# A change to a kernel

A Trainium2 kernel in Tile. Each change is traced through the code before it is run; then its result is given, and at the end why.

## The inputs

From the reference program:

~~~python
D_MODEL = 2048
BATCH = 1
SEQ = 512
DEPTH = 1
HEAD_DIM = 128
MIX_WIDTH = D_MODEL
A_HEADS = MIX_WIDTH // (2 * HEAD_DIM)
B_HEADS = MIX_WIDTH // (2 * HEAD_DIM)
A_WIDTH = A_HEADS * HEAD_DIM
B_WIDTH = B_HEADS * HEAD_DIM
DIFF_DIM = HEAD_DIM // 2
IN_WIDTH = 3 * A_WIDTH + 3 * B_WIDTH
DILATED_CONFIGS = ((128, 1), (512, 4), (2048, 16))
ROPE_THETA = 500000.0
ROPE_FRACTION = 4
D_FF = ((-(-8 * D_MODEL // 3) + 255) // 256) * 256
Q_BLOCK = 128
RMS_EPS = 1e-6
SUBLN_EPS = 1e-5
NEG_INF = -1e30
kernel_name = 'hybrid_dilated_diff_attn_encoder_block'
_drawn_inputs = setup_inputs
def setup_inputs(seed: int = 0) -> dict:
    key = jax.random.key(seed)
    ks = jax.random.split(key, 11)
    f32 = jnp.float32
    def dense(k, shape):
        return jax.random.normal(k, shape, f32) * (shape[-2] ** -0.5)
    def gain(k, shape):
        return 1.0 + 0.02 * jax.random.normal(k, shape, f32)
    return {
        'x': jax.random.normal(ks[0], (BATCH, SEQ, D_MODEL), f32),
        'norm_attn': gain(ks[1], (DEPTH, D_MODEL)),
        'w_in': dense(ks[2], (DEPTH, D_MODEL, IN_WIDTH)),
        'lambda_qk': 0.1 * jax.random.normal(ks[3], (DEPTH, 4, DIFF_DIM), f32),
        'subln': gain(ks[4], (DEPTH, 2 * DIFF_DIM)),
        'w_out': dense(ks[5], (DEPTH, MIX_WIDTH, D_MODEL)),
        'norm_ffn': gain(ks[6], (DEPTH, D_MODEL)),
        'w_gate': dense(ks[7], (DEPTH, D_MODEL, D_FF)),
        'w_up': dense(ks[8], (DEPTH, D_MODEL, D_FF)),
        'w_down': dense(ks[9], (DEPTH, D_FF, D_MODEL)),
        'norm_final': gain(ks[10], (D_MODEL,)),
    }
def setup_inputs(seed=0):
    import zlib
    import numpy as np
    out = dict(_drawn_inputs(seed))
    spreads = {}
    factors = {'norm_attn': 2.67,
     'lambda_qk': 8.0,
     'subln': 5.097,
     'norm_ffn': 4.218,
     'norm_final': 2.864}
    for name, (base, spread) in spreads.items():
        noise = np.random.default_rng([zlib.crc32(name.encode()), seed]).standard_normal(out[name].shape)
        drawn = base * np.exp(spread * noise) if base else spread * noise
        out[name] = __import__('jax').numpy.asarray(drawn.astype(out[name].dtype))
    for name, factor in factors.items():
        out[name] = (out[name] * factor).astype(out[name].dtype)
    return out
~~~

## The kernel

This version passes the check below.

~~~python
import math
from contextlib import ExitStack
import numpy as np
import concourse.bass as bass
import concourse.tile as tile
from concourse import mybir
from concourse._compat import with_exitstack
F32 = mybir.dt.float32
F32R = mybir.dt.float32r
I32 = mybir.dt.int32
AF = mybir.ActivationFunctionType
OP = mybir.AluOpType
AX = mybir.AxisListType
P = 128
S = 512
D = 2048
KT = D // P
NT = S // P
H = 8
HD = 128
FF = 5632
NF = FF // P
CF = 4
NCH = NF // CF
HC = (NCH - 1) // 2
NP = KT // 2
LAST_OUT = 4 * 8 + 2 * H * 6 - 1
EPS = 1e-6
SUB_EPS = 1e-5
LAM_INIT = 0.8 - 0.6 * math.exp(0.0)
MAGIC = 0x5F3759DF
SWAP_A = [(i + 16) % 32 for i in range(32)]
SWAP_B = [(i + 8) % 16 for i in range(16)] + list(range(16, 32))
A_STEPS = "r0,p0,r1,p1,,,s0,,s1,,s2,t0,s3,t1,,t2,o0,t3,,,o1"
B_LAST = "r0,p0,r1,p1,p2,,,s0,,s1,,s2,t0,s3,t1,,t2,o0,t3,,o1,,n0,,,,n1"
WARM = 10
B_STEPS = "r0,p0,r1,p1,p2,,,s0,,s1,,s2,t0,s3,t1,,t2,o0,t3,,,o1,,,n0,,,,,,n1"
@with_exitstack
def encoder_block(ctx: ExitStack, tc: tile.TileContext, io):
    nc = tc.nc
    pe, act, dve, pool = nc.tensor, nc.scalar, nc.vector, nc.gpsimd
    ctx.enter_context(tc.manual_schedule(engines={mybir.EngineType.PE}))
    def enter(name, bufs, **kw):
        return ctx.enter_context(tc.tile_pool(name=name, bufs=bufs, **kw))
    const = enter("const", 1)
    tiny = enter("tiny", 6)
    wst = enter("wst", 3)
    wsh = enter("wsh", 3)
    wsl = enter("wsl", 3)
    psum = enter("psum", 8, space=bass.MemoryType.PSUM)
    work = enter("work", 4, side="right")
    def stage(name, bufs, side="left"):
        return tc.alloc_tile_pool(name=name, bufs=bufs, side=side, reuse_waits="tile")
    bigx = stage("bigx", KT)
    half = stage("half", 16, "right")
    early = stage("early", 1, "right")
    biga = stage("biga", KT, "right")
    pools = {}
    def bank():
        return psum.tile([P, 512], F32, name="bank")
    def a_tile(dt=F32R):
        return biga.tile([P, 1024], dt, name="at")
    def x_tile(dt=F32R):
        return bigx.tile([P, 1024], dt, name="xt")
    def w_tile():
        return work.tile([P, 512], F32, name="wk")
    def h_tile():
        return half.tile([P, 512], F32, name="hf")
    def y_tile():
        return pools["ys"].tile([P, 512], F32, name="y")
    def c_tile():
        return pools["acts"].tile([P, 1024], F32R, name="ac")
    def small(n):
        return tiny.tile([P, n], F32, name=f"sm{n}")
    order = []
    order += [io["w1"][0, 0, b] for b in range(4)]
    for h in range(2 * H):
        for b in range(2):
            order += [io["w1"][h // 2, 1 + h % 2, 2 * b + i] for i in range(2)]
            if h < 2 * H - 2:
                order.append(io["w1"][h // 2 + 1, 0, 2 * (h % 2) + b])
    for c in range(4):
        order += [io["w2"][c, b] for b in range(8)]
    for p in range(2):
        for g in range(4):
            order += [io["w4"][c, g, b] for c in range(p * HC, (p + 1) * HC) for b in range(2)]
    order += [io["w4"][NCH - 1, g, b] for g in range(4) for b in range(2)]
    ready = []
    state = {"next": 0}
    AHEAD = 1
    def fetch():
        i = len(ready)
        st = wst.tile([P, 1024], F32, name="st")
        if i >= len(order) - 8:
            hi, lo = c_tile(), c_tile()
        else:
            hi = wsh.tile([P, 1024], F32R, name="hi")
            lo = wsl.tile([P, 1024], F32R, name="lo")
        for s in (slice(0, 256), slice(256, 1024)) if i == 0 else (slice(0, 1024),):
            nc.sync.dma_start(st[:, s], order[i][:, s])
            act.copy(hi[:, s], st[:, s])
            dve.tensor_sub(lo[:, s], st[:, s], hi[:, s].bitcast(F32))
            if s.stop == 256:
                load_x(0)
        ready.append((hi, lo))
    def batch():
        i = state["next"]
        state["next"] += 1
        last = LAST_OUT if i <= LAST_OUT else len(order) - 1
        while len(ready) <= min(i + (AHEAD if i else 0), last):
            fetch()
        return ready[i]
    ident = const.tile([P, P], F32, name="ident")
    ga = const.tile([P, KT], F32, name="ga")
    gf = const.tile([P, KT], F32, name="gf")
    xh = []
    def load_x(j):
        if j:
            st = a_tile(F32)
            nc.sync.dma_start(st, io["xT"][j])
        else:
            st = first_x
            nc.sync.dma_start(st[:, 512:], io["xT"][0][:, 512:])
        for i in range(2):
            k = 2 * j + i
            src = st[:, i * 512:(i + 1) * 512]
            t = x_tile()
            act.activation(t[:, :512], src, AF.Copy, scale=ga[:, k:k + 1])
            dve.scalar_tensor_tensor(t[:, 512:], src, ga[:, k:k + 1], t[:, :512].bitcast(F32),
                                     op0=OP.mult, op1=OP.subtract)
            xh.append(t)
    def rsqrt(v, n):
        nh = small(n)
        dve.tensor_scalar_mul(nh, v, -0.5)
        y = small(n)
        dve.tensor_scalar(y.bitcast(I32), v.bitcast(I32), 1, None, op0=OP.logical_shift_right)
        dve.tensor_scalar(y.bitcast(I32), y.bitcast(I32), -1, MAGIC, op0=OP.mult, op1=OP.add)
        for _ in range(3):
            t = small(n)
            if n == 1:
                dve.scalar_tensor_tensor(t, y, nh, y, op0=OP.mult, op1=OP.mult)
            else:
                dve.tensor_mul(t, y, y)
                dve.tensor_mul(t, t, nh)
            y2 = small(n)
            dve.scalar_tensor_tensor(y2, t, 1.5, y, op0=OP.add, op1=OP.mult)
            y = y2
        return y
    def spread(cols, n=NT):
        b = bank()
        for t in range(n):
            pe.transpose(b[:, t * P:(t + 1) * P], cols[:, t:t + 1].to_broadcast([P, P]), ident)
        return b
    def mm3(out, lh, ll, rh, rl, start, stop, **kw):
        pe.matmul(out, lh, rh, start=start, stop=False, **kw)
        pe.matmul(out, lh, rl, start=False, stop=False, **kw)
        pe.matmul(out, ll, rh, start=False, stop=stop, **kw)
    rstd = const.tile([P, NT], F32, name="rstd")
    tabs = {}
    def tables():
        rb = spread(rstd)
        for n in ("ca", "sa", "cb", "sb"):
            rows = 32 if n == "sa" else P
            t = early.tile([P, 512], F32, name=n)
            nc.sync.dma_start(t[:rows], io[n])
            dve.tensor_mul(t[:rows], t[:rows], rb[:rows])
            tabs[n] = t
    def first(b):
        nc.sync.dma_start(ident, io["ident"])
        ssq = const.tile([P, 2 * NT], F32, name="ssq")
        for t in range(NT):
            for j in range(2):
                xt = a_tile(F32)
                nc.sync.dma_start(xt, io["x"][t * P:(t + 1) * P, j * 1024:(j + 1) * 1024])
                act.activation(xt, xt, AF.Square, accum_out=ssq[:, 2 * t + j:2 * t + j + 1])
                yield
                yield
        v = small(NT)
        sv = ssq.rearrange("p (t j) -> p t j", j=2)
        dve.tensor_add(v, sv[:, :, 0], sv[:, :, 1])
        dve.tensor_scalar(v, v, 1.0 / D, EPS, op0=OP.mult, op1=OP.add)
        dve.tensor_copy(rstd, rsqrt(v, NT))
        keep_v(0, b)
        for _ in range(5):
            yield
        tables()
    def unit_v(p):
        b = [bank(), bank()]
        for kb in range(4):
            wh, wl = batch()
            for k4 in range(4):
                k = kb * 4 + k4
                if p == 0 and k % 2 == 0 and k < KT - 2:
                    load_x(k // 2 + 1)
                    if k == 0:
                        fetch()
                ws = slice(k4 * 256, (k4 + 1) * 256)
                for t in range(NT):
                    xs = slice(t * P, (t + 1) * P)
                    mm3(b[t // 2][:, (t % 2) * 256:(t % 2 + 1) * 256],
                        xh[k][:, xs], xh[k][:, 512 + t * P:512 + (t + 1) * P], wh[:, ws], wl[:, ws],
                        start=k == 0 and t % 2 == 0, stop=k == KT - 1, skip_group_check=True)
                yield
        if p == 0:
            side.append(first(b))
        else:
            keep_v(p, b)
    def keep_v(p, b):
        vh, vl = a_tile(), a_tile()
        for t in range(NT):
            src = b[t // 2][:, (t % 2) * 256:(t % 2 + 1) * 256]
            o = slice(t * 256, (t + 1) * 256)
            act.activation(vh[:, o], src, AF.Copy, scale=rstd[:, t:t + 1])
            dve.scalar_tensor_tensor(vl[:, o], src, rstd[:, t:t + 1], vh[:, o].bitcast(F32),
                                     op0=OP.mult, op1=OP.subtract)
        vpair[p] = (vh, vl)
    vpair = {}
    def rope(b, group):
        m, sw = w_tile(), w_tile()
        rows = 32 if group == "a" else P
        dve.tensor_mul(m, b, tabs["c" + group])
        dve.stream_shuffle(sw[:rows], b[:rows], SWAP_A if group == "a" else SWAP_B)
        dve.tensor_mul(sw[:rows], sw[:rows], tabs["s" + group][:rows])
        dve.tensor_add(m[:rows], m[:rows], sw[:rows])
        return m
    def unit_qk(h):
        bq, bk = bank(), bank()
        for kb in range(4):
            wh, wl = batch()
            for k4 in range(4):
                k = kb * 4 + k4
                for j, b in enumerate((bq, bk)):
                    ws = slice(k4 * 256 + j * P, k4 * 256 + (j + 1) * P)
                    mm3(b, wh[:, ws], wl[:, ws], xh[k][:, :512], xh[k][:, 512:],
                        start=k == 0, stop=k == KT - 1)
                yield
        side.append((attend_a if h < H else attend_b)(h, bq, bk))
    def unit_head(h):
        qk = unit_qk(h)
        if h % 2 == 0 and h < 2 * H - 2:
            values_of[0] = unit_v(h // 2 + 1)
        for i in range(KT):
            next(qk)
            yield
            if h < 2 * H - 2 and i % 8 == 7:
                for _ in range(4):
                    next(values_of[0])
                    yield
        for _ in qk:
            pass
        if h % 2 and h < 2 * H - 2:
            for _ in values_of[0]:
                pass
    values_of = {}
    mixes, done = {}, set()
    def transposed(pt, prob, qt):
        b = bank()
        for j in range(NT):
            pe.transpose(b[:, j * P:(j + 1) * P], prob[:, j * P:(j + 1) * P], ident)
        o = slice((qt % 2) * P, (qt % 2 + 1) * P)
        bv = b.rearrange("p (j q) -> p j q", j=NT)
        th = pt[0].rearrange("p (j q) -> p j q", j=NT)[:, :, o]
        tl = pt[1].rearrange("p (j q) -> p j q", j=NT)[:, :, o]
        act.copy(th, bv)
        dve.tensor_sub(tl, bv, th.bitcast(F32))
    def values(h, pt):
        vh, vl = vpair[h // 2]
        b = bank()
        for j in range(NT):
            vs = slice(j * 256 + (h % 2) * P, j * 256 + (h % 2 + 1) * P)
            ps = slice(j * 256, (j + 1) * 256)
            mm3(b[:, :256], vh[:, vs], vl[:, vs], pt[0][:, ps], pt[1][:, ps],
                start=j == 0, stop=j == NT - 1)
        return b
    def attend_a(h, *banks):
        prob, pts, qk, mid = {}, {}, [], {}
        def turned(i):
            mid[i] = rope(banks[i], "a")
        def parts(i):
            t = a_tile()
            act.copy(t[:, :512], mid[i])
            dve.tensor_sub(t[:, 512:], mid[i], t[:, :512].bitcast(F32))
            qk.append(t)
        def scores(qt):
            q, k = qk
            b = bank()
            qs = slice(qt * P, (qt + 1) * P)
            mm3(b, q[:, qs], q[:, 512 + qt * P:512 + (qt + 1) * P], k[:, :512], k[:, 512:],
                start=True, stop=True)
            e = w_tile()
            nmx, den, r = small(1), small(1), small(1)
            o = (NT - 1 - qt) * P
            dve.tensor_tensor_reduce(e, b, bias[:, o:o + 512], -1.0, 3.0e38, OP.add, OP.min, nmx)
            act.activation(e, e, AF.Exp, bias=nmx, scale=-1.0, accum_out=den)
            dve.reciprocal(r, den)
            dve.tensor_scalar_mul(e, e, r)
            prob[qt] = e
        def turn(qt):
            if qt % 2 == 0:
                pts[qt // 2] = (a_tile(), a_tile())
            transposed(pts[qt // 2], prob.pop(qt), qt)
        def out(i):
            b = values(h, pts[i])
            act.copy(mixes[h][:, i * 256:(i + 1) * 256], b[:, :256])
        mixes[h] = h_tile()
        for step in A_STEPS.split(","):
            for a in step.split():
                {"r": turned, "p": parts, "s": scores, "t": turn, "o": out}[a[0]](int(a[1]))
            yield
        done.add(h)
    def attend_b(h, *banks):
        prob, pts, qk, mid = {}, {}, [], {}
        lo, hi = slice(0, 64), slice(64, 128)
        c0, c1 = slice(0, 512), slice(512, 1024)
        def turned(i):
            mid[i] = rope(banks[i], "b")
        def parts(i):
            if i == 0:
                m, q = mid[0], a_tile()
                act.copy(q[lo, c0], m[lo])
                act.copy(q[hi, c1], m[hi])
                dve.tensor_sub(q[hi, c0], m[lo], q[lo, c0].bitcast(F32))
                dve.tensor_sub(q[lo, c1], m[hi], q[hi, c1].bitcast(F32))
                qk.append(q)
            elif i == 1:
                m, kh = mid[1], a_tile()
                act.copy(kh[lo, c0], m[lo])
                act.copy(kh[hi, c1], m[hi])
                act.copy(kh[hi, c0], m[lo])
                act.copy(kh[lo, c1], m[hi])
                qk.append(kh)
            else:
                m, kh, kl = mid[1], qk[1], a_tile()
                dve.tensor_sub(kl[lo, c0], m[lo], kh[lo, c0].bitcast(F32))
                dve.tensor_sub(kl[hi, c1], m[hi], kh[hi, c1].bitcast(F32))
                act.copy(kl[hi, c0], kl[lo, c0].bitcast(F32))
                act.copy(kl[lo, c1], kl[hi, c1].bitcast(F32))
                qk.append(kl)
        def scores(qt):
            q, kh, kl = qk
            e = a_tile(F32)
            nmx, r = small(2), small(1)
            for c in range(2):
                b = bank()
                qs = slice(c * 512 + qt * P, c * 512 + (qt + 1) * P)
                cs = slice(c * 512, (c + 1) * 512)
                pe.matmul(b, q[:, qs], kh[:, cs], start=True, stop=False)
                pe.matmul(b, q[:, qs], kl[:, cs], start=False, stop=True)
                dve.tensor_reduce(nmx[:, c:c + 1], b, axis=AX.X, op=OP.max, negate=True)
                act.activation(e[:, cs], b, AF.Exp, bias=nmx[:, c:c + 1],
                               accum_out=dens[:, 4 * c + qt:4 * c + qt + 1])
            dve.reciprocal(r, dens[:, 4 + qt:5 + qt])
            dve.scalar_tensor_tensor(r, r, nlam, dens[:, qt:qt + 1], op0=OP.mult, op1=OP.mult)
            dve.scalar_tensor_tensor(e[:, :512], e[:, 512:], r, e[:, :512], op0=OP.mult, op1=OP.add)
            prob[qt] = e
        def turn(qt):
            if qt % 2 == 0:
                pts[qt // 2] = (a_tile(), a_tile())
            transposed(pts[qt // 2], prob.pop(qt), qt)
        def out(i):
            b = values(h, pts[i])
            o = slice(i * 256, (i + 1) * 256)
            act.copy(mixes[h][:, o], b[:, :256])
            act.activation(sq[:, o], b[:, :256], AF.Square)
        def norm(i):
            if i == 0:
                b = bank()
                for t in range(NT):
                    pe.matmul(b[:, t:t + 1], sq[:, t * P:(t + 1) * P], ones, start=t == 0, stop=t == NT - 1,
                              skip_group_check=True)
                u, v = small(NT), small(NT)
                dve.scalar_tensor_tensor(u, dens[:, :NT], SUB_EPS, dens[:, :NT], op0=OP.mult, op1=OP.mult)
                dve.scalar_tensor_tensor(v, b[:, :NT], 1.0 / HD, u, op0=OP.mult, op1=OP.add)
                prob["r"] = rsqrt(v, NT)
            else:
                b = spread(prob["r"])
                dve.scalar_tensor_tensor(mixes[h], mixes[h], gsub, b, op0=OP.mult, op1=OP.mult)
        mixes[h] = h_tile()
        sq = w_tile()
        dens = tiny.tile([P, 2 * NT], F32, name="dens")
        for step in (B_STEPS if h < 2 * H - 1 else B_LAST).split(","):
            for a in step.split():
                {"r": turned, "p": parts, "s": scores, "t": turn, "o": out, "n": norm}[a[0]](int(a[1]))
            yield
        done.add(h)
    rest = {}
    ssq2 = const.tile([P, 16], F32, name="ssq2")
    x1t = {}
    def unit_out(c):
        xr = []
        b = [bank() for _ in range(NT)]
        for kb in range(8):
            wh, wl = batch()
            if c == 3 and kb == 4:
                load_gu(0)
            if c == 3 and kb == 7:
                for n in PRODUCTS[:2]:
                    make_gu(0, n)
            if kb == 6:
                for t in range(NT):
                    piece = w_tile()
                    nc.sync.dma_start(piece, io["x"][t * P:(t + 1) * P, c * 512:(c + 1) * 512])
                    xr.append(piece)
            for k2 in range(2):
                k = kb * 2 + k2
                if c == 0:
                    while k not in done:
                        advance()
                    m = mix_tile(k)
                    act.copy(m[:, :512], mixes[k])
                    dve.tensor_sub(m[:, 512:], mixes[k], m[:, :512].bitcast(F32))
                    mixes[k] = m
                m = mixes[k]
                ws = slice(k2 * 512, (k2 + 1) * 512)
                for t in range(NT):
                    mm3(b[t], m[:, t * P:(t + 1) * P], m[:, 512 + t * P:512 + (t + 1) * P], wh[:, ws], wl[:, ws],
                        start=k == 0, stop=k == KT - 1)
                yield
        if c == 0:
            after_attention()
        if c == 3:
            for n in PRODUCTS[2:4]:
                make_gu(0, n)
        for t in range(NT):
            y = y_tile()
            dve.tensor_add(y, b[t], xr[t])
            act.activation(xr[t], y, AF.Square, accum_out=ssq2[:, t * 4 + c:t * 4 + c + 1])
            act.dma_start(x1_kept[t, c], y)
            rest[t, c] = y
        side.append(turn_x(c))
    def place(i, dt=F32):
        return pools["mx"].tile([P, 1024], dt, name=f"m{i}")
    def mix_tile(k):
        if k < 10:
            return place(k, F32R)
        j, i = divmod(k - 10, 3)
        if i == 0:
            mix_tile.last = pools["mx"].tile([P, 7, 512], F32R, name=f"w{j}")
        return mix_tile.last[:, 2 * i:2 * i + 2].rearrange("p a q -> p (a q)")
    def after_attention():
        for p in (biga, early, half):
            p.release()
        pools["ys"] = stage("ys", 5, "right")
        pools["mk"] = stage("mk", 1, "right")
        pools["xa"] = stage("xa", 1, "right")
        pools["rb2"] = pools["mk"].tile([P, 512], F32, name="rb2")
    x1_kept = tc.dram_tile((NT, 4, P, 512), F32, name="x1_kept")
    acts_kept = tc.dram_tile((NF, P, 512), F32, name="acts_kept")
    r2 = const.tile([P, NT], F32, name="r2")
    def turn_x(c):
        for _ in range(3 if c < 3 else 1):
            yield
        for i in range(2 * c, 2 * c + 2):
            raw = pools["mk"].tile([P, 1024], F32, name="raw").rearrange("p (a q) -> p a q", a=4)
            sums = pools["mk"].tile([P, 1024], F32, name="sums").rearrange("p (a q) -> p a q", a=4)
            for j in range(2):
                k = 2 * i + j
                q = k % 4
                b = bank()
                for n, t in enumerate((2, 3, 0, 1) if j == 0 else range(NT)):
                    pe.transpose(b[:, n * P:(n + 1) * P], rest[t, c][:, q * P:(q + 1) * P], ident)
                act.activation(raw[:, 2 * j:2 * j + 2].rearrange("p a q -> p (a q)"), b, AF.Copy,
                               scale=gf[:, k:k + 1])
                yield
            at = (pools["xa"], f"cp{i}") if i < 6 else (pools["mx"], f"w{i - 6}")
            cp = at[0].tile([P, 7, 512], F32R, name=at[1])
            dve.tensor_sub(sums[:, 0::2], raw[:, 1::2], raw[:, 0:1].to_broadcast([P, 2, 256]))
            dve.scalar_tensor_tensor(sums[:, 1], sums[:, 0], -1.0, raw[:, 3], op0=OP.mult, op1=OP.subtract)
            dve.scalar_tensor_tensor(sums[:, 3], sums[:, 1], -1.0, raw[:, 2], op0=OP.mult, op1=OP.subtract)
            for o, src in ((slice(0, 3), raw[:, 1:4]), (slice(3, 7), sums)):
                act.copy(cp[:, o, :256], src)
                dve.tensor_sub(cp[:, o, 256:], src, cp[:, o, :256].bitcast(F32))
            x1t[i] = cp
            yield
        if c == 3:
            v = small(NT)
            dve.tensor_reduce(v, ssq2.rearrange("p (t c) -> p t c", t=NT), axis=AX.X, op=OP.add)
            dve.tensor_scalar(v, v, 1.0 / D, EPS, op0=OP.mult, op1=OP.add)
            dve.tensor_copy(r2, rsqrt(v, NT))
            yield
            yield
            b = spread(r2)
            dve.tensor_copy(pools["rb2"], b)
    acts = {}
    PRODUCTS = ("11", "s2", "s3", "s1", "12", "22", "s4")
    OPERAND = {"11": 0, "12": 1, "s4": 2, "s1": 3, "s2": 4, "s3": 5, "22": 6}
    made, raws, ring = [], {}, [0]
    at = [0]
    def load_gu(f):
        w = {}
        for j, n in enumerate(("11", "22", "21", "12")):
            if n == "21":
                w[n] = wst.tile([P, 1024], F32, name="st")
            else:
                w[n] = place(at[0] % 6)
                at[0] += 1
            nc.sync.dma_start(w[n], io["w3"][f, j])
        raws[f] = w
    def make_gu(f, n):
        if n == "11":
            if f + 1 < NF:
                load_gu(f + 1)
        w = raws[f]
        if n == "s2":
            w["s3"] = wst.tile([P, 1024], F32, name="st")
            dve.tensor_add(w["s3"], w["11"], w["21"])
            w["s1"] = w["21"]
            dve.tensor_add(w["s1"], w["21"], w["22"])
            w["s2"] = w["11"]
            dve.tensor_add(w["s2"], w["s1"], w["11"])
        elif n == "s4":
            w["s4"] = w["s2"]
            dve.tensor_add(w["s4"], w["s2"], w["12"])
        i = ring[0]
        ring[0] += 1
        j = i % 5
        hi = place(6 + j, F32R) if j < 2 else wsh.tile([P, 1024], F32R, name="hi")
        lo = place(8 + j, F32R) if j < 2 else wsl.tile([P, 1024], F32R, name="lo")
        act.copy(hi, w[n])
        dve.tensor_sub(lo, w[n], hi.bitcast(F32))
        made.append((hi, lo))
    def made_gu(f, i):
        while len(made) <= min(f * 7 + i + (3 if f or i else 0), NF * 7 - 1):
            make_gu(*divmod_gu(len(made)))
        return made[f * 7 + i]
    def divmod_gu(j):
        return j // 7, PRODUCTS[j % 7]
    def unit_gu(f):
        al, be, gm, de = bank(), bank(), bank(), bank()
        into = {"11": al, "s2": be, "s3": gm, "s1": de, "12": al, "22": gm, "s4": de}
        left, right = slice(0, 256), slice(256, 512)
        u2, t = w_tile(), w_tile()
        both = pools["mk"].tile([P, 1024], F32, name=("raw", "sums")[f % 2]).rearrange("p (h n q) -> p h n q", h=2, n=2)
        g, up = y_tile(), y_tile()
        def product(i, pairs):
            n = PRODUCTS[i]
            wh, wl = made_gu(f, i)
            o = into[n]
            for p in pairs:
                x = x1t[p][:, OPERAND[n]]
                ws = slice(p * P, (p + 1) * P)
                pe.matmul(o, wh[:, ws], x, start=p == 0 and i < 4, stop=False, skip_group_check=True)
                pe.matmul(o[:, left], wl[:, ws], x[:, left], start=False, stop=p == NP - 1, skip_group_check=True)
        def after(i):
            if i == 0:
                act.copy(u2, al)
            elif i == 1:
                dve.tensor_add(u2, be, u2)
            elif i == 2:
                dve.tensor_add(t, gm, u2)
            elif i == 3:
                dve.tensor_add(both[:, 1].rearrange("p n q -> p (n q)"), de, t)
            elif i == 4:
                act.copy(up[:, left], al[:, right])
                dve.tensor_add(up[:, left], al[:, left], up[:, left])
            elif i == 5:
                dve.tensor_add(both[:, 0].rearrange("p n q -> p (n q)"), gm, u2)
                dve.tensor_add(g.rearrange("p (h q) -> p h q", h=2), both[:, :, 0], both[:, :, 1])
                dve.tensor_mul(g, g, pools["rb2"])
                act.activation(g, g, AF.Silu, scale=-1.0)
            elif i == 6:
                dve.tensor_add(t, de, u2)
                dve.tensor_add(up[:, right], t[:, left], t[:, right])
        if f == 0:
            for i in range(4):
                product(i, range(6))
                yield
                if i:
                    yield
                    yield
            while side:
                advance()
            for i in range(4):
                product(i, range(6, 8))
                after(i)
                yield
        else:
            for i in range(4):
                product(i, range(8))
                after(i)
                yield
        for i in range(4, 7):
            product(i, range(8))
            after(i)
            if f == NF - 1 and i == 4:
                for n in range(2):
                    act_tile(n)
                    fetch()
            yield
        dve.tensor_mul(g, g, up)
        nc.sync.dma_start(acts_kept[f], g)
    def act_tile(f):
        if f not in acts:
            src = y_tile()
            nc.sync.dma_start(src, acts_kept[f])
            a = pools["mk"].tile([P, 1024], F32R, name=("raw", "sums")[f]) if f < 2 else c_tile()
            act.copy(a[:, :512], src)
            dve.tensor_sub(a[:, 512:], src, a[:, :512].bitcast(F32))
            acts[f] = a
        return acts[f]
    def load_rest():
        for t in range(NT):
            for c in range(4):
                y = pools["rest"].tile([P, 512], F32, name=f"rest{t}{c}")
                nc.sync.dma_start(y, x1_kept[t, c])
                rest[t, c] = y
    def to_rest(t, g, b):
        dve.scalar_tensor_tensor(rest[t, g], b, r2[:, t:t + 1], rest[t, g], op0=OP.mult, op1=OP.add)
    def unit_dn(p, g):
        b = [bank() for _ in range(NT)]
        fs = range(p * HC * CF, (p + 1) * HC * CF)
        for f in fs:
            if f % 2 == 0:
                w = batch()
            if g == 0:
                act_tile(min(f + 1, fs[-1]))
            elif g == 3:
                act_tile(min(fs[-1] + 1 + (f - fs[0]) // 5, NF - 1))
            a = act_tile(f)
            ws = slice((f % 2) * 512, (f % 2 + 1) * 512)
            for t in range(NT):
                mm3(b[t], a[:, t * P:(t + 1) * P], a[:, 512 + t * P:512 + (t + 1) * P],
                    w[0][:, ws], w[1][:, ws], start=f == fs[0], stop=f == fs[-1])
            yield
        for t in range(NT):
            to_rest(t, g, b[t])
    def unit_last():
        w = [batch() for _ in range(8)]
        for t in range(NT):
            for g in range(4):
                b = bank()
                for f in range(CF):
                    a, (wh, wl) = act_tile((NCH - 1) * CF + f), w[g * 2 + f // 2]
                    ws = slice((f % 2) * 512, (f % 2 + 1) * 512)
                    mm3(b, a[:, t * P:(t + 1) * P], a[:, 512 + t * P:512 + (t + 1) * P],
                        wh[:, ws], wl[:, ws], start=f == 0, stop=f == CF - 1)
                yield
                to_rest(t, g, b)
                finish(t, g)
    gfin = []
    def load_gfin():
        for j in range(2):
            t = c_tile().bitcast(F32)
            nc.sync.dma_start(t, io["gfin"][:, j * 1024:(j + 1) * 1024].to_broadcast([P, 1024]))
            gfin.append(t)
    ssq3 = const.tile([P, 16], F32, name="ssq3")
    so_far = {}
    def finish(t, g):
        y = rest[t, g]
        jk = w_tile()
        col = ssq3[:, t * 4 + g:t * 4 + g + 1]
        act.activation(jk, y, AF.Square, accum_out=col)
        dve.tensor_mul(y, y, gfin[g // 2][:, (g % 2) * 512:(g % 2 + 1) * 512])
        v = small(1)
        dve.scalar_tensor_tensor(v, col, 1.0 / D, so_far.get(t, epsc), op0=OP.mult, op1=OP.add)
        so_far[t] = v
        if g == 3:
            r = rsqrt(v, 1)
            for c in range(4):
                if c % 2:
                    act.activation(rest[t, c], rest[t, c], AF.Copy, scale=r)
                else:
                    dve.tensor_scalar_mul(rest[t, c], rest[t, c], r)
                nc.sync.dma_start(io["out"][t * P:(t + 1) * P, c * 512:(c + 1) * 512], rest[t, c])
    side = []
    def advance():
        for g in list(side):
            try:
                next(g)
            except StopIteration:
                side.remove(g)
    def drive(unit, rate=1):
        for _ in unit:
            for _ in range(rate):
                advance()
    warm = w_tile().bitcast(mybir.dt.bfloat16)[:, :512]
    dve.memset(warm, 0.0)
    wb = bank()
    for i in range(WARM):
        pe.matmul(wb, warm[:, :P], warm, start=i == 0, stop=i == WARM - 1)
    epsc = const.tile([P, 1], F32, name="epsc")
    dve.memset(epsc, EPS)
    act.activation(small(1), epsc, AF.Exp)
    first_x = a_tile(F32)
    nc.sync.dma_start(first_x[:, :512], io["xT"][0][:, :512])
    nc.sync.dma_start(ga, io["ga"])
    drive(unit_v(0))
    bias = early.tile([P, 896], F32, name="bias")
    nc.sync.dma_start(bias, io["bias"])
    nc.sync.dma_start(gf, io["gf"])
    gsub = const.tile([P, 1], F32, name="gsub")
    nc.sync.dma_start(gsub, io["subln"])
    dve.tensor_scalar_mul(gsub, gsub, 1.0 - LAM_INIT)
    ones = const.tile([P, 1], F32, name="ones")
    dve.memset(ones, 1.0)
    lam = w_tile()[:, :4 * 64]
    nc.sync.dma_start(lam, io["lambda_qk"].to_broadcast([P, 256]))
    dots = const.tile([P, 2], F32, name="dots")
    for i in range(2):
        dve.tensor_mul(lam[:, i * 128:i * 128 + 64], lam[:, i * 128:i * 128 + 64], lam[:, i * 128 + 64:i * 128 + 128])
        dve.tensor_reduce(dots[:, i:i + 1], lam[:, i * 128:i * 128 + 64], axis=AX.X, op=OP.add)
    act.activation(dots, dots, AF.Exp)
    nlam = const.tile([P, 1], F32, name="nlam")
    dve.tensor_sub(nlam, dots[:, 1:2], dots[:, 0:1])
    dve.tensor_scalar_add(nlam, nlam, -LAM_INIT)
    for h in range(2 * H):
        drive(unit_head(h))
    bigx.release()
    pools["mx"] = stage("mx", 1)
    for c in range(4):
        drive(unit_out(c), 2 if c == 0 else 1)
    for f in range(NF):
        drive(unit_gu(f))
    for n in ("mx", "xa"):
        pools[n].release()
    pools["acts"] = stage("acts", 28)
    pools["rest"] = stage("rest", 1, "right")
    load_rest()
    for p in range(2):
        for g in range(4):
            drive(unit_dn(p, g))
    load_gfin()
    drive(unit_last())
    for n in ("acts", "rest", "mk", "ys"):
        pools[n].release()
def _layout(inputs):
    f = {k: np.ascontiguousarray(v) for k, v in inputs.items()}
    x = f["x"][0]
    a = {"x": x, "xT": np.ascontiguousarray(x.T.reshape(8, 2, P, S).transpose(0, 2, 1, 3)).reshape(8, P, 1024)}
    a["ga"] = np.ascontiguousarray(f["norm_attn"][0].reshape(KT, P).T)
    a["gf"] = np.ascontiguousarray(f["norm_ffn"][0].reshape(KT, P).T)
    a["subln"] = f["subln"].reshape(P, 1)
    a["gfin"] = f["norm_final"].reshape(1, D)
    a["lambda_qk"] = f["lambda_qk"].reshape(1, 256)
    w = f["w_in"][0].reshape(4, 4, P, 2, 3, 4, 2, HD)
    w1 = np.empty((2, 4, 3, 4, P, 4, 2, HD), np.float32)
    w1[:, :, 0] = w[:, :, :, :, 2].transpose(3, 4, 0, 2, 1, 5, 6)
    for h in range(2):
        w1[:, :, 1 + h] = w[:, :, :, :, :2, :, h].transpose(3, 5, 0, 2, 1, 4, 6)
    a["w1"] = w1.reshape(H, 3, 4, P, 1024)
    a["w2"] = np.ascontiguousarray(
        f["w_out"][0].reshape(8, 2, P, 4, 512).transpose(3, 0, 2, 1, 4)).reshape(4, 8, P, 1024)
    pair = lambda w, j: w.reshape(NP, 2, P, NF, P)[:, j].transpose(2, 1, 0, 3).reshape(NF, P, 1024)
    up, gate = f["w_up"][0], f["w_gate"][0]
    a["w3"] = np.ascontiguousarray(np.stack([pair(up, 0), pair(gate, 1), pair(gate, 0), pair(up, 1)], axis=1))
    a["w4"] = np.ascontiguousarray(
        f["w_down"][0].reshape(NCH, 2, 2, P, 4, 512).transpose(0, 4, 1, 3, 2, 5)).reshape(NCH, 4, 2, P, 1024)
    def rope(rot, dim):
        inv = np.power(500000.0, -np.arange(0, rot, 2) / rot).astype(np.float32)
        ang = np.arange(S, dtype=np.float32)[None, :] * inv[:, None]
        c, s = np.cos(ang.astype(np.float64)), np.sin(ang.astype(np.float64))
        cc = np.concatenate([c, c, np.ones((dim - rot, S))]) * dim ** -0.25
        ss = np.concatenate([-s, s, np.zeros((dim - rot, S))]) * dim ** -0.25
        return cc.astype(np.float32), ss.astype(np.float32)
    ca, sa = rope(32, 128)
    cb, sb = rope(16, 64)
    a["ca"], a["sa"] = ca, np.ascontiguousarray(sa[:32])
    a["cb"], a["sb"] = np.concatenate([cb, cb]), np.concatenate([sb, sb])
    dist = np.abs(np.arange(896)[None, :] - 384 - np.arange(P)[:, None])
    count = (dist <= 64).astype(np.float64)
    count += (dist <= 256) & (dist % 4 == 0)
    count += (dist <= 1024) & (dist % 16 == 0)
    a["bias"] = np.where(count > 0, np.log(np.maximum(count, 1)), -1e30).astype(np.float32)
    a["ident"] = np.eye(P, dtype=np.float32)
    return a
def _build(arrays):
    import concourse.bacc as bacc
    nc = bacc.Bacc("TRN2", target_bir_lowering=False, num_devices=1, dynamic_dma_scratch_size=1024)
    io = {n: nc.dram_tensor(n, a.shape, mybir.dt.from_np(a.dtype), kind="ExternalInput").ap()
          for n, a in arrays.items()}
    io["out"] = nc.dram_tensor("out", (S, D), F32, kind="ExternalOutput").ap()
    with tile.TileContext(nc) as tc:
        encoder_block(tc, io)
    return nc
def kernel(**inputs):
    from concourse.bass_utils import run_bass_kernel_spmd as run
    arrays = _layout({k: np.asarray(v) for k, v in inputs.items()})
    nc = _build(arrays)
    r = run(nc, [arrays], core_ids=[0])
    return r.results[0]["out"].reshape(1, S, D)
~~~

## The check

Each version is built for the chip and then run in the instruction-level simulator with its race detector on. The run must end, and the outputs must be finite and agree with the reference within bounds. A version can fail by a data race, a semaphore race, a deadlock, NaN or inf, wrong values, a read of memory that it has not written, or a refusal by the build. The simulator fills memory that was never written with NaN and refuses most reads of bytes that still belong to an earlier tile. Tile gives a tile its slot at its first write; tiles of one tag take their slots in the order in which the code first writes them, while other ready work may be reordered; a deadlock over slots is found when the kernel is built.

## Change 1, to the kernel above

~~~diff
--- before.py
+++ after.py
@@ -488,13 +488,17 @@
     at = [0]
     def load_gu(f):
         w = {}
-        for j, n in enumerate(("11", "22", "21", "12")):
-            if n == "21":
+        blocks = {n: io["w3"][f, j] for j, n in enumerate(("11", "22", "21", "12"))}
+        for n in ("11", "22", "21", "12") if f < 2 else ("11", "s3", "s1", "12", "22"):
+            if n in ("21", "s3", "s1"):
                 w[n] = wst.tile([P, 1024], F32, name="st")
             else:
                 w[n] = place(at[0] % 6)
                 at[0] += 1
-            nc.sync.dma_start(w[n], io["w3"][f, j])
+            sum_of = {"s3": ("11", "21"), "s1": ("21", "22")}.get(n, (n,))
+            nc.sync.dma_start(w[n], blocks[sum_of[0]])
+            if len(sum_of) == 2:
+                pool.dma_start(w[n], blocks[sum_of[1]], accum_op=OP.add)
         raws[f] = w
     def make_gu(f, n):
         if n == "11":
@@ -502,10 +506,11 @@
                 load_gu(f + 1)
         w = raws[f]
         if n == "s2":
-            w["s3"] = wst.tile([P, 1024], F32, name="st")
-            dve.tensor_add(w["s3"], w["11"], w["21"])
-            w["s1"] = w["21"]
-            dve.tensor_add(w["s1"], w["21"], w["22"])
+            if f < 2:
+                w["s3"] = wst.tile([P, 1024], F32, name="st")
+                dve.tensor_add(w["s3"], w["11"], w["21"])
+                w["s1"] = w["21"]
+                dve.tensor_add(w["s1"], w["21"], w["22"])
             w["s2"] = w["11"]
             dve.tensor_add(w["s2"], w["s1"], w["11"])
         elif n == "s4":
@@ -765,7 +770,7 @@
     return a
 def _build(arrays):
     import concourse.bacc as bacc
-    nc = bacc.Bacc("TRN2", target_bir_lowering=False, num_devices=1, dynamic_dma_scratch_size=1024)
+    nc = bacc.Bacc("TRN2", target_bir_lowering=False, num_devices=1, dynamic_dma_scratch_size=2048)
     io = {n: nc.dram_tensor(n, a.shape, mybir.dt.from_np(a.dtype), kind="ExternalInput").ap()
           for n, a in arrays.items()}
     io["out"] = nc.dram_tensor("out", (S, D), F32, kind="ExternalOutput").ap()
~~~

### Trace

1. The diff, hunk by hunk.
 - `load_gu`: for `f < 2` the order 11, 22, 21, 12 stays, with "21" in tag `st` of `wst`. For `f >= 2` it loads 11, s3, s1, 12, 22: s3 and s1 each take an `st` tile, filled by `nc.sync.dma_start` and then by `pool.dma_start(..., accum_op=OP.add)`.
 - `make_gu`: at "s2" the `st` tile for s3 and the s3/s1 adds remain only for `f < 2`. The line `dve.tensor_add(w["s2"], w["s1"], w["11"])` runs for every f.
 - `_build`: `dynamic_dma_scratch_size` goes from 1024 to 2048.

2. Is the arithmetic the same for `f >= 2`? `sum_of` gives s3 = 11 + 21 and s1 = 21 + 22, the sums the two adds made. s2 = s1 + 11 is written over `w["11"]`; the hi/lo of "11" were taken one product earlier. s4 = s2 + 12. `blocks` indexes `io["w3"][f, j]` in the layout order 11, 22, 21, 12. Every name in PRODUCTS has an entry in `w` at its use. The values are unchanged apart from rounding-order effects that do not exist for a two-term sum.

3. Is the accumulating DMA legal and ordered? The Trainium skill's DMA page ties per-element accumulation to SWDGE, so `pool` is the right queue. Source and destination are both F32, and the destination is SBUF with each element named once. The same page warns that an accumulate reads its destination and writes it later, so the earlier plain DMA must be waited for by its semaphore. Both DMAs name the tile `w[n]`, and the dependency tracking turns this write-after-write into a semaphore wait. The later `act.copy(hi, w[n])` is ordered behind the accumulate in the same way. That closes the race.

4. Does the larger scratch still fit? Per partition, taking small tiles as padded to 32 bytes:
 - Common: `wst`, `wsh`, `wsl` 3 × 12288 = 36864; `work` 4 × 2048 = 8192; `const` about 1024; `tiny` 6 × 4 × 32 = 768. Sum 46848.
 - Attention: `bigx` 65536, `biga` 65536, `half` 32768, `early` 4 × 2048 + 3584 = 11776. Sum 175616, with the common part 222464, with a scratch of 2048: 224512.
 - Gate/up: `mx` 10 × 4096 + 2 × 14336 = 69632; `xa` 6 × 14336 = 86016; `ys` 10240; `mk` 2048 + 8192 = 10240. Sum 176128, with the common part and scratch 225024.
 - The active size is 224 KiB = 229376, so 4352 bytes remain in the tightest phase. Down: 114688 + 32768 + 20480 + 46848 + 2048 = 216832. It fits.

5. The `m0`..`m5` slots. f = 0 takes m0 (11), m1 (22), m2 (12); f = 1 takes m3, m4, m5; f = 2 takes m0 (11), m1 (12), m2 (22). `load_gu(2)` is emitted in `make_gu(1, "11")`, after all seven products of f = 0 have been made, so the last reader of each old tile is earlier in the code. Three per f still alternates between the two halves; no fault here.

6. The `st` slots: three of them, from `wst = enter("wst", 3)`. The weight fetches stop at index 127 = `LAST_OUT` before `make_gu(0, "11")` runs at `c == 3 and kb == 7`, so from there only the gate/up tiles use the tag. In code order:
 - A = "21" of f = 0, in `load_gu(0)`.
 - B = "21" of f = 1, in `load_gu(1)`, called by `make_gu(0, "11")`.
 - C = "s3" of f = 0, in `make_gu(0, "s2")`.
 - D = "s3" of f = 2 and E = "s1" of f = 2, both in `load_gu(2)`, called at the head of `make_gu(1, "11")`.
 - F = "s3" of f = 1, in `make_gu(1, "s2")`, because `f < 2` still holds there.
 Before the change, the step for D and E allocated one tile, "21" of f = 2.

7. Who holds the slots when F is first written? C is freed by product (0, s3), made index 2. A, reused as s1 of f = 0, is freed by made index 3. D and E take these two slots. B stays live: it is the operand of F in `dve.tensor_add(w["s3"], w["11"], w["21"])`, and is then reused by `w["s1"] = w["21"]` until its hi and lo are made at index 10. So B, D and E hold all three slots, and F needs a fourth. Before the change the live set there was B, "21" of f = 2 and F: exactly three.

8. Can one of the three be freed without F?
 - B: its write as s1 must follow F's read of it, and its release follows that write. B waits for F.
 - D: its readers are the `act.copy(hi, ...)` and the subtract of product (2, s3), made index 16, j = 1. That hi tile is `place(7, F32R)`, tag m7, whose previous holder is index 11, product (1, "12"). It is released only once PE has run that product.
 - PE follows the code order under `manual_schedule`, so product (1, "12") comes after product (1, "s3"), index 9, whose hi and lo read F. D waits for F.
 - E: its readers include the add for s2 of f = 2, and last the hi/lo of (2, "s1"), index 17, j = 2. That uses a `wsh` "hi" tile; tiles of this tag are first written in code order, behind index 9, whose hi reads F. E waits for F.

9. Could F get its slot before D or E? Tiles of one tag are first written in the order of the code, and `load_gu(f + 1)` stands before the s2 branch that writes F. D and E therefore come first, with their DMAs on `nc.sync`. They have no reason to wait, since A and C become free through f = 0 products that need nothing from F. The order D, E, F is fixed, so the cycle does not depend on timing: F waits for a slot, and every holder of a slot waits for F.

10. The steady state, for comparison, with f at 2 or more: `load_gu(f + 1)` wants two tiles while s3 and s1 of f are live. The third slot takes s3 of f + 1. The s1 DMA of f + 1 waits for the readers of s3 of f, index 7f + 2, which need only loads already issued and PE product 7f − 3. That wait ends. The fault lies at the hand-over from f = 1 to f = 2 alone.

11. Weighing. Sums, accumulate legality, DMA order and SBUF size all hold. The slot cycle on tag `st` in steps 6 to 9 is met on every schedule, and a slot deadlock is found when the kernel is built, before any value is computed. The forecast is a deadlock at `dve.tensor_add(w["s3"], w["11"], w["21"])` of f = 1.

Verdict before the run: it deadlocks (chance of passing: 4 in 100).

### Result

The version deadlocked.

~~~text
DeadlockException: Deadlock detected!
Tile m3_8238 (needed by I-8239, InstDMACopy from kernel.py::499) is waiting for a slot of tag 'm3' (without tag= or offset=, a tile's tag is its name) of pool 'mx' (bufs=1); all of that tag's slots are held by m3_7826.
Tile m4_8246 (needed by I-8247, InstDMACopy from kernel.py::499) is waiting for a slot of tag 'm4' (without tag= or offset=, a tile's tag is its name) of pool 'mx' (bufs=1); all of that tag's slots are held by m4_7828.
Tile m5_8248 (needed by I-8249, InstDMACopy from kernel.py::499) is waiting for a slot of tag 'm5' (without tag= or offset=, a tile's tag is its name) of pool 'mx' (bufs=1); all of that tag's slots are held by m5_7832.
Tile st_8092 (needed by I-8093, InstTensorTensor from kernel.py::511) is waiting for a slot of tag 'st' (without tag= or offset=, a tile's tag is its name) of pool 'wst' (bufs=3); all of that tag's slots are held by st_7830, st_8060, st_8063.
Tile m2_8425 (needed by I-8426, InstDMACopy from kernel.py::499) is waiting for a slot of tag 'm2' (without tag= or offset=, a tile's tag is its name) of pool 'mx' (bufs=1); all of that tag's slots are held by m2_8068.
Tile m1_8423 (needed by I-8424, InstDMACopy from kernel.py::499) is waiting for a slot of tag 'm1' (without tag= or offset=, a tile's tag is its name) of pool 'mx' (bufs=1); all of that tag's slots are held by m1_8066.
Tile m0_8415 (needed by I-8416, InstDMACopy from kernel.py::499) is waiting for a slot of tag 'm0' (without tag= or offset=, a tile's tag is its name) of pool 'mx' (bufs=1); all of that tag's slots are held by m0_8058.
Tile m7_8297 (needed by I-8299, InstTensorCopy from kernel.py::524) is waiting for a slot of tag 'm7' (without tag= or offset=, a tile's tag is its name) of pool 'mx' (bufs=1); all of that tag's slots are held by m7_8174.
If the tiles on a line above must be live at the same time, raise bufs= for their tag or give some of them another tag.
  line 783, in kernel: nc = _build(arrays)
[cut]
~~~

## Trying a fix

Steps 6 to 9 found this. `st_8092`, for I-8093 at line 511, is F; `st_7830`, `st_8060` and `st_8063` are B, D and E. The repair writes F before D and E, so the load for f = 2 moves behind F's add.

~~~diff
--- before.py
+++ after.py
@@ -503,5 +503,5 @@
     def make_gu(f, n):
         if n == "11":
-            if f + 1 < NF:
+            if f + 1 < NF and f != 1:
                 load_gu(f + 1)
         w = raws[f]
@@ -512,4 +512,6 @@
                 w["s1"] = w["21"]
                 dve.tensor_add(w["s1"], w["21"], w["22"])
+                if f == 1:
+                    load_gu(2)
             w["s2"] = w["11"]
             dve.tensor_add(w["s2"], w["s1"], w["11"])
~~~

F and D now take the slots of C and A, freed at made indices 2 and 3. E waits for F or B, freed at 9 and 10, and neither needs a load of f = 2. `raws[2]` exists well before index 14, and no space is added. The remaining risk is the accumulating DMA itself, which has not yet run in the simulator, and a wait on the sync queue behind E; the count finds no cycle there. Chance of passing: 85 in 100.

The patched version passed the check.

The code now writes F, D, E in that order at the hand-over, and the build finds no slot cycle there or elsewhere; the patched version was not run on a chip. The patch cures the fault. Both hunks act together, so neither is proven alone. All accumulating loads and the larger scratch stay. What it gives up is one product of lead in the code for the loads of f = 2.

## Why change 1 failed

Tiles of one tag are first written in code order, so a first write that must come before any holder of a slot can be freed has to stand ahead of the prefetch that fills the tag, unless the tag is given another slot or some of its tiles another tag. The rule comes from the stated slot order, and the code and the message bear it out. Before the change `load_gu(2)` took one `st` tile, which left the third slot for the s3 of f = 1.

On a chip. The build stops while the instructions are being ordered, so no program exists and nothing reaches a chip.

The trace in hindsight. The forecast was right, by the real cause. Steps 6 to 9 decided it, naming B, D, E and F and the m7 link the message prints.

Step 4 is false: "4352 bytes remain in the tightest phase". During `unit_out(0)`, `mx` stands beside `biga`, `half` and `early`: 69632 + 65536 + 32768 + 11776 = 179712. With 46848 and 2048 this is 228608, leaving 768 of 229376.

Step 6 is false: "from there only the gate/up tiles use the tag". At `f == NF - 1 and i == 4`, `fetch()` writes `st` again. The cycle at f = 1 is untouched.

The patched version keeps the 2048 scratch and the accumulating DMAs, which settles the fit and their order in the check. It also keeps the load at "11" for every f from 2 on that has a successor, so the steady state of step 10 ran and ended.

To carry over. When a prefetch starts to take more slots of a tag, list the live tiles of that tag at the hand-over from the old form to the new one. Check whether a later first write of the same tag must happen before any holder can be freed.
